# Layer-1 query statistics and rotary on the Vector engine: the query-square reduction split out and placed among the transposed-head copies

A Trainium2 kernel in raw Bass, reviewed for correctness before it was run.

## The reference

~~~python
import math
import jax, jax.numpy as jnp
from jax import lax
import numpy as np
D_MODEL = 1024
BATCH = 1
SEQ = 256
DEPTH = 2
CHUNK = 64
Q_BLOCK = 128
ROPE_THETA = 10000.0
EPS = 1e-6
A_HEADS = 4
A_HEAD_DIM = 64
A_V_DIM = 2 * A_HEAD_DIM
B_HEADS = 8
B_KV_HEADS = 2
B_HEAD_DIM = 64
WINDOW = 128
WINDOW_CHUNKS = WINDOW // CHUNK
A_Q = A_HEADS * 2 * A_HEAD_DIM
A_K = A_HEADS * 2 * A_HEAD_DIM
A_V = A_HEADS * A_V_DIM
B_Q = B_HEADS * B_HEAD_DIM
B_K = B_KV_HEADS * B_HEAD_DIM
B_V = B_KV_HEADS * B_HEAD_DIM
L0_IN = A_Q + A_K + A_V + B_Q + B_K + B_V
L0_OUT = A_V + B_Q
L0_SPLIT = (A_Q, A_Q + A_K, A_Q + A_K + A_V, A_Q + A_K + A_V + B_Q,
            A_Q + A_K + A_V + B_Q + B_K)
C_HEADS = 16
C_Q_RANK = 256
C_KV_RANK = 128
C_NOPE = 64
C_ROPE = 32
C_V = 64
C_QK = C_NOPE + C_ROPE
C_IN = C_Q_RANK + C_KV_RANK + C_ROPE
C_OUT = C_HEADS * C_V
D_FF = 2816
N_EXPERTS = 8
TOP_K = 2
D_FF_EXPERT = 3584
kernel_name = "hybrid_diff_swa_mla_moe_trunk"
def rms_norm(x, g):
    xf = x.astype(jnp.float32)
    y = xf * lax.rsqrt(jnp.mean(xf * xf, axis=-1, keepdims=True) + EPS)
    return (y * g.astype(jnp.float32)).astype(x.dtype)
def rope_tables(seq, dim):
    pos = jnp.arange(seq, dtype=jnp.float32)
    inv = ROPE_THETA ** (-jnp.arange(0, dim, 2, dtype=jnp.float32) / dim)
    ang = pos[:, None] * inv[None, :]
    return jnp.cos(ang), jnp.sin(ang)
def apply_rope(x, cos, sin):
    shape = (1, cos.shape[0]) + (1,) * (x.ndim - 3) + (cos.shape[1],)
    c = cos.reshape(shape).astype(x.dtype)
    s = sin.reshape(shape).astype(x.dtype)
    x1, x2 = jnp.split(x, 2, axis=-1)
    return jnp.concatenate([x1 * c - x2 * s, x2 * c + x1 * s], axis=-1)
def to_blocks(x):
    nb = x.shape[1] // Q_BLOCK
    x = x.reshape((x.shape[0], nb, Q_BLOCK) + x.shape[2:])
    return jnp.moveaxis(x, 1, 0)
def from_blocks(y):
    y = jnp.moveaxis(y, 0, 1)
    return y.reshape((y.shape[0], y.shape[1] * y.shape[2]) + y.shape[3:])
def chunk_causal_mask(block_idx, seq):
    q_chunk = (block_idx * Q_BLOCK + jnp.arange(Q_BLOCK)) // CHUNK
    k_chunk = jnp.arange(seq) // CHUNK
    return k_chunk[None, :] <= q_chunk[:, None]
def masked_softmax(s, mask):
    return jax.nn.softmax(jnp.where(mask, s, -jnp.inf), axis=-1)
def diff_attention(q, k, v, lam):
    scale = A_HEAD_DIM ** -0.5
    seq = k.shape[1]
    nb = seq // Q_BLOCK
    def one_block(args):
        b, qb = args
        s = jnp.einsum('bqhmd,bkhmd->bhmqk', qb, k).astype(jnp.float32) * scale
        p = masked_softmax(s, chunk_causal_mask(b, seq))
        w = p[:, :, 0] - lam * p[:, :, 1]
        return jnp.einsum('bhqk,bkhd->bqhd', w.astype(v.dtype), v)
    return from_blocks(lax.map(one_block, (jnp.arange(nb), to_blocks(q))))
def swa_sink_attention(q, k, v, sinks):
    B, S, _, D = q.shape
    nb = S // Q_BLOCK
    G = B_HEADS // B_KV_HEADS
    scale = B_HEAD_DIM ** -0.5
    qb = q.reshape(B, nb, Q_BLOCK, B_KV_HEADS, G, D)
    def band(t):
        tp = jnp.pad(t, ((0, 0), (Q_BLOCK, 0), (0, 0), (0, 0)))
        tb = tp.reshape(B, nb + 1, Q_BLOCK, B_KV_HEADS, D)
        return jnp.concatenate([tb[:, :-1], tb[:, 1:]], axis=2)
    kb, vb = band(k), band(v)
    q_pos = jnp.arange(S).reshape(nb, Q_BLOCK)
    k_pos = jnp.arange(nb)[:, None] * Q_BLOCK - Q_BLOCK + jnp.arange(2 * Q_BLOCK)[None, :]
    qc = (q_pos // CHUNK)[:, :, None]
    kc = (k_pos // CHUNK)[:, None, :]
    mask = (k_pos >= 0)[:, None, :] & (kc <= qc) & (kc >= qc - WINDOW_CHUNKS)
    s = jnp.einsum('bnqhgd,bnkhd->bnhgqk', qb, kb).astype(jnp.float32) * scale
    s = jnp.where(mask[None, :, None, None], s, -jnp.inf)
    sink = sinks.astype(jnp.float32).reshape(1, 1, B_KV_HEADS, G, 1, 1)
    m = jnp.maximum(jnp.max(s, axis=-1, keepdims=True), sink)
    e = jnp.exp(s - m)
    p = e / (jnp.sum(e, axis=-1, keepdims=True) + jnp.exp(sink - m))
    out = jnp.einsum('bnhgqk,bnkhd->bnqhgd', p.astype(v.dtype), vb)
    return out.reshape(B, S, B_HEADS, D)
def dense_chunk_causal_attention(q, k, v, scale):
    seq = k.shape[1]
    nb = seq // Q_BLOCK
    def one_block(args):
        b, qb = args
        s = jnp.einsum('bqhd,bkhd->bhqk', qb, k).astype(jnp.float32) * scale
        p = masked_softmax(s, chunk_causal_mask(b, seq))
        return jnp.einsum('bhqk,bkhd->bqhd', p.astype(v.dtype), v)
    return from_blocks(lax.map(one_block, (jnp.arange(nb), to_blocks(q))))
def hybrid_a_b_mixer(h, w_in, a_q_norm, a_k_norm, a_lambda, a_subln,
                     b_q_norm, b_k_norm, b_sinks, w_out, cos, sin, layer):
    B, S, _ = h.shape
    z = h @ w_in
    aq, ak, av, bq, bk, bv = jnp.split(z, L0_SPLIT, axis=-1)
    aq = apply_rope(rms_norm(aq.reshape(B, S, A_HEADS, 2, A_HEAD_DIM), a_q_norm), cos, sin)
    ak = apply_rope(rms_norm(ak.reshape(B, S, A_HEADS, 2, A_HEAD_DIM), a_k_norm), cos, sin)
    av = av.reshape(B, S, A_HEADS, A_V_DIM)
    lam_init = 0.8 - 0.6 * math.exp(-0.3 * layer)
    lf = a_lambda.astype(jnp.float32)
    lam = jnp.exp(jnp.sum(lf[0] * lf[1])) - jnp.exp(jnp.sum(lf[2] * lf[3])) + lam_init
    a_out = diff_attention(aq, ak, av, lam)
    a_out = rms_norm(a_out, a_subln) * (1.0 - lam_init)
    bq = apply_rope(rms_norm(bq.reshape(B, S, B_HEADS, B_HEAD_DIM), b_q_norm), cos, sin)
    bk = apply_rope(rms_norm(bk.reshape(B, S, B_KV_HEADS, B_HEAD_DIM), b_k_norm), cos, sin)
    bv = bv.reshape(B, S, B_KV_HEADS, B_HEAD_DIM)
    b_out = swa_sink_attention(bq, bk, bv, b_sinks)
    merged = jnp.concatenate([a_out.reshape(B, S, A_V), b_out.reshape(B, S, B_Q)], axis=-1)
    return merged @ w_out
def mla_mixer(h, w_in, q_lora_norm, kv_lora_norm, w_uq, w_ukv, q_norm, k_norm,
              w_out, cos, sin):
    B, S, _ = h.shape
    z = h @ w_in
    c_q, c_kv, k_rope = jnp.split(z, (C_Q_RANK, C_Q_RANK + C_KV_RANK), axis=-1)
    c_q = rms_norm(c_q, q_lora_norm)
    c_kv = rms_norm(c_kv, kv_lora_norm)
    q = (c_q @ w_uq).reshape(B, S, C_HEADS, C_QK)
    kv = (c_kv @ w_ukv).reshape(B, S, C_HEADS, C_NOPE + C_V)
    k_nope, v = jnp.split(kv, (C_NOPE,), axis=-1)
    k_r = jnp.broadcast_to(k_rope[:, :, None, :], (B, S, C_HEADS, C_ROPE))
    k = jnp.concatenate([k_nope, k_r], axis=-1)
    q = rms_norm(q, q_norm)
    k = rms_norm(k, k_norm)
    q = jnp.concatenate([q[..., :C_NOPE], apply_rope(q[..., C_NOPE:], cos, sin)], axis=-1)
    k = jnp.concatenate([k[..., :C_NOPE], apply_rope(k[..., C_NOPE:], cos, sin)], axis=-1)
    out = dense_chunk_causal_attention(q, k, v, C_QK ** -0.5)
    return out.reshape(B, S, C_OUT) @ w_out
def swiglu(h, w_gu, w_down):
    g, u = jnp.split(h @ w_gu, 2, axis=-1)
    return (jax.nn.silu(g) * u) @ w_down
def moe_swiglu(h, w_router, w_gu, w_down):
    logits = (h @ w_router).astype(jnp.float32)
    vals, idx = lax.top_k(logits, TOP_K)
    gates = jax.nn.softmax(vals, axis=-1)
    combine = jnp.sum(jax.nn.one_hot(idx, N_EXPERTS, dtype=jnp.float32) * gates[..., None], axis=-2)
    y = jnp.zeros_like(h)
    for e in range(N_EXPERTS):
        y = y + combine[..., e:e + 1].astype(h.dtype) * swiglu(h, w_gu[e], w_down[e])
    return y
def setup_inputs(seed: int = 0) -> dict:
    key = jax.random.key(seed)
    ks = jax.random.split(key, 32)
    def w(k, shape, fan_in):
        return jax.random.normal(k, shape, jnp.float32) * fan_in ** -0.5
    def gain(k, n):
        return 1.0 + 0.05 * jax.random.normal(k, (n,), jnp.float32)
    return {
        "x": jax.random.normal(ks[0], (BATCH, SEQ, D_MODEL), jnp.float32),
        "l0_norm_attn": gain(ks[1], D_MODEL),
        "l0_w_in": w(ks[2], (D_MODEL, L0_IN), D_MODEL),
        "l0_a_q_norm": gain(ks[3], A_HEAD_DIM),
        "l0_a_k_norm": gain(ks[4], A_HEAD_DIM),
        "l0_a_lambda": 0.1 * jax.random.normal(ks[5], (4, A_HEAD_DIM), jnp.float32),
        "l0_a_subln": gain(ks[6], A_V_DIM),
        "l0_b_q_norm": gain(ks[7], B_HEAD_DIM),
        "l0_b_k_norm": gain(ks[8], B_HEAD_DIM),
        "l0_b_sinks": 0.5 * jax.random.normal(ks[9], (B_HEADS,), jnp.float32),
        "l0_w_out": w(ks[10], (L0_OUT, D_MODEL), L0_OUT),
        "l0_norm_ffn": gain(ks[11], D_MODEL),
        "l0_ffn_w_gu": w(ks[12], (D_MODEL, 2 * D_FF), D_MODEL),
        "l0_ffn_w_down": w(ks[13], (D_FF, D_MODEL), D_FF),
        "l1_norm_attn": gain(ks[14], D_MODEL),
        "l1_c_w_in": w(ks[15], (D_MODEL, C_IN), D_MODEL),
        "l1_c_q_lora_norm": gain(ks[16], C_Q_RANK),
        "l1_c_kv_lora_norm": gain(ks[17], C_KV_RANK),
        "l1_c_w_uq": w(ks[18], (C_Q_RANK, C_HEADS * C_QK), C_Q_RANK),
        "l1_c_w_ukv": w(ks[19], (C_KV_RANK, C_HEADS * (C_NOPE + C_V)), C_KV_RANK),
        "l1_c_q_norm": gain(ks[20], C_QK),
        "l1_c_k_norm": gain(ks[21], C_QK),
        "l1_c_w_out": w(ks[22], (C_OUT, D_MODEL), C_OUT),
        "l1_norm_ffn": gain(ks[23], D_MODEL),
        "l1_router": w(ks[24], (D_MODEL, N_EXPERTS), D_MODEL),
        "l1_exp_w_gu": w(ks[25], (N_EXPERTS, D_MODEL, 2 * D_FF_EXPERT), D_MODEL),
        "l1_exp_w_down": w(ks[26], (N_EXPERTS, D_FF_EXPERT, D_MODEL), D_FF_EXPERT),
    }
def reference(x, l0_norm_attn, l0_w_in, l0_a_q_norm, l0_a_k_norm, l0_a_lambda, l0_a_subln,
              l0_b_q_norm, l0_b_k_norm, l0_b_sinks, l0_w_out, l0_norm_ffn, l0_ffn_w_gu,
              l0_ffn_w_down, l1_norm_attn, l1_c_w_in, l1_c_q_lora_norm, l1_c_kv_lora_norm,
              l1_c_w_uq, l1_c_w_ukv, l1_c_q_norm, l1_c_k_norm, l1_c_w_out, l1_norm_ffn,
              l1_router, l1_exp_w_gu, l1_exp_w_down):
    seq = x.shape[1]
    cos64, sin64 = rope_tables(seq, A_HEAD_DIM)
    cos32, sin32 = rope_tables(seq, C_ROPE)
    for layer in range(DEPTH):
        if layer % 2 == 0:
            h = rms_norm(x, l0_norm_attn)
            x = x + hybrid_a_b_mixer(h, l0_w_in, l0_a_q_norm, l0_a_k_norm, l0_a_lambda,
                                     l0_a_subln, l0_b_q_norm, l0_b_k_norm, l0_b_sinks,
                                     l0_w_out, cos64, sin64, layer)
            h = rms_norm(x, l0_norm_ffn)
            x = x + swiglu(h, l0_ffn_w_gu, l0_ffn_w_down)
        else:
            h = rms_norm(x, l1_norm_attn)
            x = x + mla_mixer(h, l1_c_w_in, l1_c_q_lora_norm, l1_c_kv_lora_norm, l1_c_w_uq,
                              l1_c_w_ukv, l1_c_q_norm, l1_c_k_norm, l1_c_w_out, cos32, sin32)
            h = rms_norm(x, l1_norm_ffn)
            x = x + moe_swiglu(h, l1_router, l1_exp_w_gu, l1_exp_w_down)
    return x
_drawn_inputs = setup_inputs
def setup_inputs(seed=0):
    import zlib
    import numpy as np
    out = dict(_drawn_inputs(seed))
    spreads = {}
    factors = {'l0_b_q_norm': 4.691,
     'l0_b_k_norm': 4.711,
     'l0_b_sinks': 8.0,
     'l1_c_q_lora_norm': 3.955,
     'l1_c_kv_lora_norm': 3.08,
     'l1_c_q_norm': 8.0,
     'l1_c_k_norm': 4.146}
    for name, (base, spread) in spreads.items():
        noise = np.random.default_rng([zlib.crc32(name.encode()), seed]).standard_normal(out[name].shape)
        drawn = base * np.exp(spread * noise) if base else spread * noise
        out[name] = __import__('jax').numpy.asarray(drawn.astype(out[name].dtype))
    for name, factor in factors.items():
        out[name] = (out[name] * factor).astype(out[name].dtype)
    return out
~~~

## The kernel before

This version failed with a data race:

~~~text
RaceCondition: Single-core race (core 0)
READ(arena2) without proper synchronization with prior op WRITE(arena2) which is DVE instruction #405, but this READ is only synchronized with DVE instructions through #402.
Prior Instruction I-8392 : DVE TensorCopy wait:S[qk_transposed]>=16 out=[dt.float32@arena2_set+3072:[[8192, 96], [256, 4], [1, 128]]] in=[dt.float32@PS_set+1536:[[4096, 96], [1, 512]]]  update:S[qkT_copied]++1
Current Instruction I-8394 : DVE TensorReduce wait:S[q_squared]>=2 out=[dt.float32@stat_set+118:[[136, 128], [1, 16]]] in=[dt.float32@arena2_set+2560:[[8192, 128], [96, 16], [1, 96]]] op=AluOpType.add axis=AxisListType.X  update:S[dve_step]++1
~~~

Parts that the change does not touch are left out, as marked.

~~~python
import math
import numpy as np
import concourse.bass as bass
from concourse import mybir
from contextlib import ExitStack
P = 128
D = 1024
SEQ = 256
NT = SEQ // P
KC = D // P
CHUNK = 64
EPS = 1e-6
A_HEADS, A_MAPS, HD, A_VD = 4, 2, 64, 128
B_HEADS, B_KV = 8, 2
ZA_Q, ZA_K, ZA_V = 0, 512, 1024
ZB_Q, ZB_K, ZB_V = 1536, 2048, 2176
L0_IN = 2304
N_QK_A, N_QK_B = 16, 10
C_HEADS, C_NOPE, C_ROPE, C_V = 16, 64, 32, 64
C_QK = C_NOPE + C_ROPE
C_QR, C_KVR = 256, 128
C_IN = C_QR + C_KVR + C_ROPE
FF = 2816
NE, FFE = 8, 3584
LAM_INIT = 0.8 - 0.6 * math.exp(-0.3 * 0)
NEG = -1.0e30
COLS = 512
RING = 6
SLOTS = 3
PIECE = 2048
# ... lines 31 to 39 left out
LATE = SLOTS
# ... lines 41 to 45 left out
UQ = dense_pieces("w_uq", C_QR, C_HEADS * C_QK)
UKV = [("w_ukv", 0, 0, 1, 2048)]
# ... lines 48 to 59 left out
FFN = ffn_pieces()
FFN_CHUNKS = -(-FF // COLS)
def transposes_act(k, c1):
    return k + 1 < FFN_CHUNKS and c1 == (2 if k + 2 == FFN_CHUNKS else 4)
GROUP = 32
SETS = 3
CHUNKS_DN = 4
# ... lines 67 to 74 left out
EXP = expert_order()
NU = len(EXP)
HOMES = 15
LOOP_HOMES = 14
NG = 3
CAP = NG * GROUP
GROUPS_AT = (3, 2, 3, 3, 2, 3, 3, 2)
RANK_AT = (4, 0, 1, 5, 2, 3, 6)
PASSES = 3
# ... lines 84 to 86 left out
TRANSFERS = [1] * NU
SLOT0 = [GROUP * sum(GROUPS_AT[:i]) for i in range(NE + 1)]
RUNS = ((0, 1), (1, 2), (2, 4), (4, 5), (5, 7), (7, 8))
BLOCK0 = (0, 128, 256, 384, 512, 608, SLOT0[NE])
SCATTER_AT = {2: 0, 3: 1, 5: 2, 6: 3, 7: 4}
MARKS = NT * len(RUNS)
GATHER_AT = {0: (1, 3), 2: (3, 5), 4: (5, 7), 6: (7, 8)}
GATHERS = {0: (0, 1)} | {i0: (i0, i1) for i0, i1 in GATHER_AT.values()}
# ... lines 95 to 122 left out
STREAM = IN0 + OUT0 + FFN + IN1 + UKV + UQ + OUT1
FILL = (3, 1)
SCAT_BANKS = (3, 4, 5, 7)
ADD_BANKS = (3, 4, 5, 7)
LAST_BANKS = (0, 1, 2, 6)
SLAB = 16512
HI_AHEAD, LO_AHEAD = 4, 5
U0 = len(STREAM)
HOME_OF = [14] + [(U0 - RING + i) % RING for i in range(RING)]
# ... lines 132 to 140 left out
X_FFN = 12
X_NORM2 = X_FFN + NT * FFN_CHUNKS
X_LORA = X_NORM2 + 4
X_MERGE1 = X_LORA + 2
X_NORM3 = X_MERGE1 + 4
X_ACT = NT * FFN_CHUNKS
MAIN_LANDED = [sum(TRANSFERS[k % NU] for k in range(h, NE * NU, HOMES)) for h in range(HOMES)]
F_OUT0, F_UP, F_FFN, F_IN1, F_UKV, F_UQ, F_OUT1 = 1, 2, 3, 6, 7, 8, 9
GAIN_AT = {"w_in0": 0, "ffn_g": KC, "ffn_u": KC, "w_in1": 2 * KC, "w_uq": 4 * KC, "w_ukv": 4 * KC + 2}
G_MOE, N_GAINS = 3 * KC, 4 * KC + 3
R_NORM0, R_QK0, R_SUB, R_NORM1, R_NORM2, R_LORA, R_KQ1, R_NORM3 = 0, 2, 10, 12, 14, 16, 18, 22
R_COLS = [1, 1] + [n for n in IN0_HEADS for _ in range(NT)] + [4, 4, 1, 1, 1, 1, 2, 2, 16, 16, 16, 16, 1, 1]
R_OFF = [sum(R_COLS[:i]) for i in range(len(R_COLS))]
def build(nc, A):
    f32, f32r, i32 = mybir.dt.float32, mybir.dt.float32r, mybir.dt.int32
    ALU, ACT, AX = mybir.AluOpType, mybir.ActivationFunctionType, mybir.AxisListType
    ctx = ExitStack()
    with ctx:
        def sb(name, shape, dt=f32):
            return ctx.enter_context(nc.sbuf_tensor(name, shape, dt))
        def sem(name):
            return ctx.enter_context(nc.semaphore(name))
# ... lines 163 to 245 left out
        rope_tmp = hflat[:, 1536:2048]
        q1 = (hflat[:, 0:1536], arena3[:, 1024:2560])
        tab0 = tabs[:, 0:1024].rearrange("p (k t c d) -> p k t c d", k=4, t=NT, c=2)
        tab1 = tabs[:, 0:512].rearrange("p (k t c) -> p k t c", k=2, t=NT)
        PS = ctx.enter_context(nc.psum_tensor("PS", [P, 8, COLS], f32))
        def bank(b):
# ... lines 252 to 283 left out
        evacuated = sem("evacuated")
        qk_normed = sem("qk_normed")
        qk_transposed = sem("qk_transposed")
        qkT_ready = sem("qkT_ready")
# ... lines 288 to 403 left out
        def _(pool):
# ... lines 405 to 421 left out
            def rsqrt(r):
                pool.wait_ge(ms_ready, r + 1)
                s = stat[:, R_OFF[r]:R_OFF[r] + R_COLS[r]]
                pool.tensor_tensor(s, s, neg_half[:, 0:R_COLS[r]], ALU.pow).then_inc(rstd_ready, 1)
            def build_tables(tab, g, half, lead, cos0):
                table = [rope[:, :, cos0 + j * half:cos0 + (j + 1) * half] for j in range(3)]
                for k in range(g.shape[1]):
                    c, s = tab(k)
                    if lead and k == 0:
                        link(pool.tensor_tensor(c[:, :, 0:lead], bc(g[:, 0, 0:lead], 1, NT), bc(g[:, 1, 0:lead], 1, NT),
                                                ALU.mult))
                    g0, g1 = g[:, k, lead:lead + half], g[:, k, lead + half:lead + 2 * half]
                    link(pool.tensor_tensor(c[:, :, lead:lead + half], bc(g0, 1, NT), table[0], ALU.mult))
                    link(pool.tensor_tensor(c[:, :, lead + half:lead + 2 * half], bc(g1, 1, NT), table[0], ALU.mult))
                    link(pool.tensor_tensor(s[:, :, half:2 * half], bc(g0, 1, NT), table[1], ALU.mult))
                    link(pool.tensor_tensor(s[:, :, 0:half], bc(g1, 1, NT), table[2], ALU.mult))
            rsqrt(R_NORM0)
            rsqrt(R_NORM0 + 1)
# ... lines 440 to 456 left out
            pool.wait_ge(lora_loaded, 32)
            build_tables(lambda k: (tab1[:, k, :, 0:96], tab1[:, k, :, 96:128]), raw_gains1, 16, 64, 96)
            pool.engine_nop().then_inc(tabs_built, 1)
            for r in range(R_LORA, R_KQ1):
                rsqrt(r)
            half = C_ROPE // 2
            for t in range(NT):
                pool.wait_ge(evacuated, 11 + t)
                pool.wait_ge(squared, 17 + t)
                kr, out, tmp = z1[:, t, C_QR + C_KVR:C_IN], k_rope[:, t, 0:32], k_rope[:, t, 32:64]
                cos, sin = tab1[:, 1, t, C_NOPE:C_QK], tab1[:, 1, t, 96:128]
                link(pool.tensor_tensor(tmp[:, 0:half], kr[:, half:], sin[:, 0:half], ALU.mult))
                link(pool.tensor_tensor(tmp[:, half:], kr[:, 0:half], sin[:, half:], ALU.mult))
                link(pool.tensor_tensor(out, kr, cos, ALU.mult))
                link(pool.tensor_tensor(out, out, tmp, ALU.add))
                pool.tensor_scalar(k_rope[:, t, 64:65], k_rope[:, t, 64:65], C_QK * EPS, None, ALU.add)\
                    .then_inc(key_rotated, 1)
            for r in range(R_KQ1, R_NORM3):
# ... lines 475 to 489 left out
        def _(a):
# ... lines 491 to 687 left out
            for t in range(NT):
# ... lines 689 to 691 left out
                else:
                    a.wait_ge(used, first(UKV) + 1)
                kb = k1[:, t, :].rearrange("p (s n) -> p s n", n=C_QK)
                o = R_OFF[R_LORA + t]
                for n in range(4):
                    src = bank(4 * t + n).rearrange("p (s n) -> p s n", n=C_NOPE + C_V)
                    a.activation(kb[:, 4 * n:4 * n + 4, 0:C_NOPE], src[:, :, 0:C_NOPE], ACT.Copy,
                                 scale=stat[:, o + 1:o + 2]).then_inc(k_ready, 1)
                a.wait_ge(k_ready, 4 * t + 4)
                if t:
                    a.wait_ge(ms_ready, R_KQ1 + 1)
                a.activation(k_sq.rearrange("p (s n) -> p s n", n=C_NOPE), kb[:, :, 0:C_NOPE], ACT.Square)\
                    .then_inc(squared, 1)
                if t == 0:
                    split_ahead(first(UKV))
            def query_copies(t):
# ... lines 708 to 713 left out
                for n in range(3):
                    a.activation(q1[t][:, n * COLS:(n + 1) * COLS], bank(4 * t + n), ACT.Copy,
                                 scale=stat[:, o:o + 1]).then_inc(q_evac, 1)
                a.wait_ge(q_evac, 3 * t + 3)
                if t:
                    a.wait_ge(ms_ready, R_KQ1 + NT + 1)
                a.activation(q_sq, q1[t], ACT.Square).then_inc(q_squared, 1)
            def last_values():
                vb = v1[:, 1, :].rearrange("p (s n) -> p s n", n=C_V)
                o = R_OFF[R_LORA + 1]
                for n in range(4):
                    src = bank(4 + n).rearrange("p (s n) -> p s n", n=C_NOPE + C_V)
                    ins = a.activation(vb[:, 4 * n:4 * n + 4, :], src[:, :, C_NOPE:], ACT.Copy,
                                       scale=stat[:, o + 1:o + 2])
                ins.then_inc(v_ready, 1)
# ... lines 729 to 731 left out
            for t in range(NT):
                for q, dst in enumerate((kT1, qT1)):
                    for g in range(3):
                        if t == 0 and q == 1 and g == 2:
                            a.wait_ge(ms_ready, R_KQ1 + 2 * NT)
                        copy_heads(8 + 8 * t + 4 * q + g, dst[0:C_QK, 4 * g:4 * g + 4, t * P:(t + 1) * P],
                                   bank(4 * t + g)[0:C_QK, :].rearrange("p (s n) -> p s n", s=4))
            attention(16, "C", [first(UQ) + i for i in range(len(UQ))])
            split_h(X_MERGE1)
# ... lines 741 to 845 left out
        def _(v):
# ... lines 847 to 887 left out
            def norm_mean(r, nsq, t):
                v.wait_ge(squared, nsq + t + 1)
                mean_square(r + t, 1.0 / D)
            def rotate(zt, nh, width, lead, half, cos, sin):
                s = zt.rearrange("p (s n) -> p s n", n=width)
                tmp = rope_tmp[:, 0:nh * 2 * half].rearrange("p (s n) -> p s n", n=2 * half)
                link(v.tensor_tensor(tmp[:, :, 0:half], s[:, :, lead + half:lead + 2 * half],
                                     bc(sin[:, 0:half], 1, nh), ALU.mult))
                link(v.tensor_tensor(tmp[:, :, half:2 * half], s[:, :, lead:lead + half],
                                     bc(sin[:, half:2 * half], 1, nh), ALU.mult))
                link(v.tensor_tensor(s, s, bc(cos, 1, nh), ALU.mult))
                return v.tensor_tensor(s[:, :, lead:], s[:, :, lead:], tmp, ALU.add)
# ... lines 900 to 1024 left out
                v.wait_ge(tabs_built, 1)
            def chunk_heads(t, q):
                n = IN0_ORDER[q]
                return z[:, t, n * COLS:n * COLS + IN0_HEADS[q] * HD]
            for i, (_, n, c0, c1, w) in enumerate(IN0):
                def task():
                    q = IN0_ORDER.index(n)
                    if q == 4:
                        return
                    nh = IN0_HEADS[q]
                    if q == 0:
                        early_values()
                    for t in range(NT):
                        r = R_QK0 + 2 * q + t
                        v.wait_ge(squared, 3 + 2 * q + t)
                        link(v.tensor_reduce(stat[:, R_OFF[r]:R_OFF[r] + nh],
                                             sq[:, t * COLS:t * COLS + nh * HD].rearrange("p (s n) -> p s n", n=HD),
                                             AX.X, ALU.add))
                        mean_square(r, 1.0 / HD)
                    for t in range(NT):
                        r = R_QK0 + 2 * q + t
                        link(rotate(chunk_heads(t, q), nh, HD, 0, HD // 2, tab0[:, tables[q], t, 0, :],
                                    tab0[:, tables[q], t, 1, :]))
                        v.wait_ge(rstd_ready, r + 1)
                        if q in (1, 3):
                            s = chunk_heads(t, q).rearrange("p (s n) -> p s n", n=HD)
                            v.tensor_tensor(s, s, bc(stat[:, R_OFF[r]:R_OFF[r] + nh], 2, HD), ALU.mult)\
                                .then_inc(qk_normed, 1)
                        else:
                            query_scale(t, 8 if q == 0 else 0, r, nh, HD ** -0.5)
                if 1 < i < len(IN0) - LATE:
                    split_ahead(i)
                if c1 == KC:
                    v.wait_ge(used, i + 1)
                    task()
            def copy_heads(i, dst, b):
                v.wait_ge(qk_transposed, i + 1)
                v.tensor_copy(dst, b).then_inc(qkT_copied, 1)
            for t in range(NT):
                for g in range(1, 4, 2):
                    m = min(4, 13 - 4 * g)
                    copy_heads(4 * t + g, qkT0[:, 4 * g:4 * g + m, t * P:(t + 1) * P],
                               bank(4 * t + g)[:, 0:m * P].rearrange("p (s n) -> p s n", s=m))
            v.wait_ge(lam_exp, 2)
            link(v.tensor_tensor(lam[:, 4:5], lam[:, 3:4], lam[:, 2:3], ALU.subtract))
            link(v.tensor_scalar(lam[:, 4:5], lam[:, 4:5], -LAM_INIT, None, ALU.add))
            attention(0, "AB", range(len(IN0) - LATE, len(IN0)))
            split_h(X_MERGE0)
            f0 = first(FFN)
            def halves1():
                split_half(X_NORM1, 0, 0, 2)
                split_half(X_NORM1 + 1, 1, 0, 3)
            residual(OUT0, F_OUT0, halves1)
            split_ahead(f0 - 2)
            split_half(X_NORM1 + 2, 0, 1, 2)
            split_half(X_NORM1 + 3, 1, 1, 3)
            for t in range(NT):
                norm_mean(R_NORM1, 12, t)
            split_ahead(f0 - 1)
            def silu_gate(k, t, w):
                v.wait_ge(sig_ready, 2 * k + t + 1)
                v.scalar_tensor_tensor(out=act[:, t, 0:w], in0=sig[:, t, 0:w], scalar=1.0, in1=bank(t)[:, 0:w],
                                       op0=ALU.add, op1=ALU.mult).then_inc(silu_step, 1)
            def silu_up(k, t, w):
                v.wait_ge(silu_step, 2 * k + t + 1)
                v.scalar_tensor_tensor(out=act[:, t, 0:w], in0=act[:, t, 0:w], scalar=ffn_scale[:, t, 1:2],
                                       in1=bank(2 + t)[:, 0:w], op0=ALU.mult, op1=ALU.mult).then_inc(act_ready, 1)
            for i, (name, k, c0, c1, w) in enumerate(FFN):
                def silus():
                    for t in range(NT):
                        silu_gate(k, t, w)
                        silu_up(k, t, w)
                def first_silus():
                    for t in range(NT):
                        silu_gate(k, t, w)
                    v.wait_ge(first_tile, F_UP)
                    silu_up(k, 0, w)
                    v.wait_ge(used, f0 + i + 1)
                    silu_up(k, 1, w)
                def split_act(kk, ww):
                    nj = ww // P
                    for t in range(NT):
                        s = (slice(None), slice(0, nj), slice(t * P, (t + 1) * P))
                        split_bank(X_FFN + 2 * kk + t, aT_lo[s], aT_hi[s],
                                   bank(2 + t)[:, 0:ww].rearrange("p (j n) -> p j n", j=nj))
                def acts():
                    split_act(k + 1, min(COLS, FF - (k + 1) * COLS))
                if name == "ffn_u" and c1 == KC and k:
                    after(f0 + i, silus)
                elif name == "ffn_u" and c1 == KC:
                    first_silus()
                    split_act(0, w)
                    split_ahead(f0 + i)
                elif name == "ffn_d" and transposes_act(k, c1):
                    after(f0 + i, acts)
                elif i + 1 < len(FFN):
                    after(f0 + i)
            def add_ffn(t, n):
                if t + n < 2:
                    v.wait_ge(first_tile, F_FFN + 2 * t + n)
                else:
                    v.wait_ge(used, f0 + len(FFN))
                add_residual(t, n, bank(4 + 2 * t + n))
            add_ffn(0, 0)
            add_ffn(0, 1)
            add_ffn(1, 0)
            split_half(X_NORM2, 0, 0, 0)
            split_half(X_NORM2 + 1, 0, 1, 1)
            add_ffn(1, 1)
            norm_mean(R_NORM2, 14, 0)
            split_half(X_NORM2 + 2, 1, 0, 2)
            split_half(X_NORM2 + 3, 1, 1, 3)
            norm_mean(R_NORM2, 14, 1)
            split_ahead(f0 + len(FFN) - 1)
            for t in range(NT):
                s = (slice(None), slice(0, 3), slice(t * P, (t + 1) * P))
                split_bank(X_LORA + t, hT_lo[s], hT_hi[s], bank(6 + t)[:, 0:3 * P].rearrange("p (c n) -> p c n", c=3))
                o = R_OFF[R_LORA + t]
                v.wait_ge(squared, 17 + t)
                link(v.tensor_scalar(stat[:, o:o + 1], stat[:, o:o + 1], 1.0 / C_QR, EPS, ALU.mult, ALU.add))
                v.tensor_scalar(stat[:, o + 1:o + 2], stat[:, o + 1:o + 2], 1.0 / C_KVR, EPS, ALU.mult, ALU.add)\
                    .then_inc(ms_ready, 1)
            for n in range(2):
                split_ahead(first(IN1) + n)
            v.wait_ge(tabs_built, 2)
            half = C_ROPE // 2
            def key_sums(t):
                r = R_KQ1 + t
                s = stat[:, R_OFF[r]:R_OFF[r] + C_HEADS]
                v.wait_ge(squared, 19 + t)
                v.wait_ge(key_rotated, t + 1)
                link(v.tensor_reduce(s, k_sq.rearrange("p (s n) -> p s n", n=C_NOPE), AX.X, ALU.add))
                v.tensor_scalar(s, s, k_rope[:, t, 64:65], 1.0 / C_QK, ALU.add, ALU.mult).then_inc(ms_ready, 1)
            def key_heads(t):
                r = R_KQ1 + t
                s = stat[:, R_OFF[r]:R_OFF[r] + C_HEADS]
                kb = k1[:, t, :].rearrange("p (s n) -> p s n", n=C_QK)
                v.wait_ge(rstd_ready, r + 1)
                v.tensor_tensor(kb[:, :, 0:C_NOPE], kb[:, :, 0:C_NOPE], bc(s, 2, C_NOPE), ALU.mult)
                v.tensor_tensor(kb[:, :, C_NOPE:], bc(k_rope[:, t, 0:C_ROPE], 1, C_HEADS), bc(s, 2, C_ROPE), ALU.mult)\
                    .then_inc(qk_normed, 1)
            def values(t):
                vb = v1[:, t, :].rearrange("p (s n) -> p s n", n=C_V)
                o = R_OFF[R_LORA + t]
                for n in range(4):
                    src = bank(4 * t + n).rearrange("p (s n) -> p s n", n=C_NOPE + C_V)
                    v.wait_ge(k_ready, 4 * t + n + 1)
                    ins = v.tensor_scalar(vb[:, 4 * n:4 * n + 4, :], src[:, :, C_NOPE:], stat[:, o + 1:o + 2], None,
                                          ALU.mult)
                ins.then_inc(v_copied, 1)
            def query_heads(t):
                r = R_KQ1 + NT + t
                v.wait_ge(q_squared, t + 1)
                link(v.tensor_reduce(stat[:, R_OFF[r]:R_OFF[r] + C_HEADS],
                                     q_sq.rearrange("p (s n) -> p s n", n=C_QK), AX.X, ALU.add))
                mean_square(r, 1.0 / C_QK)
                rotate(q1[t], C_HEADS, C_QK, C_NOPE, half, tab1[:, 0, t, 0:96], tab1[:, 0, t, 96:128])\
                    .then_inc(qk_normed, 1)
            def transposed_heads(t, q):
                g = 3
                copy_heads(8 + 8 * t + 4 * q + g, (kT1, qT1)[q][0:C_QK, 4 * g:4 * g + 4, t * P:(t + 1) * P],
                           bank(4 * t + g)[0:C_QK, :].rearrange("p (s n) -> p s n", s=4))
            for t in range(NT):
                v.wait_ge(rstd_ready, R_LORA + t + 1)
                if t == 0:
                    values(t)
                key_sums(t)
                if t == 0:
                    split_ahead(first(UKV))
            key_heads(0)
            query_heads(0)
            transposed_heads(0, 0)
            key_heads(1)
            transposed_heads(0, 1)
            query_heads(1)
            transposed_heads(1, 0)
            for t in range(NT):
                v.wait_ge(rstd_ready, R_KQ1 + NT + t + 1)
                query_scale(t, 0, R_KQ1 + NT + t, C_HEADS, C_QK ** -0.5)
            transposed_heads(1, 1)
            attention(16, "C", [first(UQ) + i for i in range(len(UQ))])
            split_h(X_MERGE1)
            def copy_half(g):
                v.wait_ge(transposed, X_NORM3 + 2 * g + 2)
                v.tensor_copy(x_cols[:, 4 * g:4 * g + 4, P:2 * P], bank(2 + g).rearrange("p (c n) -> p c n", c=4))\
                    .then_inc(x_copied_odd, 1)
            residual(OUT1, F_OUT1, lambda: copy_half(0))
            norm_mean(R_NORM3, 20, 0)
            copy_half(1)
            L = rt[:, 32:48]
            Lt = L.rearrange("p (t e) -> p t e", t=NT)
            norm_mean(R_NORM3, 20, 1)
            v.wait_ge(routed, 1)
            v.tensor_copy(logits_T, bank(4)[:, 0:SEQ]).then_inc(logits_out, 1)
            v.wait_ge(moe_loaded, 64)
            v.wait_ge(tabs_built, 3)
            v.wait_ge(folded, 1)
            v.wait_ge(rstd_ready, R_NORM3 + NT)
            o = R_OFF[R_NORM3]
            link(v.tensor_tensor(Lt, bank(5)[:, 0:NT * NE].rearrange("p (t e) -> p t e", t=NT),
                                 bc(stat[:, o:o + NT], 2, NE), ALU.mult))
            link(v.tensor_reduce(rt[:, 48:50], Lt, AX.X, ALU.max))
            v.tensor_tensor(rt[:, 16:32].rearrange("p (t e) -> p t e", t=NT), Lt, bc(rt[:, 48:50], 2, NE),
                            ALU.subtract).then_inc(router_step, 1)
            gt = rt[:, 64:192].rearrange("p (t e f) -> p t e f", t=NT, e=NE)
            eq = rt[:, 256:384].rearrange("p (t e f) -> p t e f", t=NT, e=NE)
            sel = rt[:, 192:208]
            gates = rt[:, 208:224]
            mine, others = bc(Lt, 3, NE), bc(Lt, 2, NE)
            link(v.tensor_tensor(gt, others, mine, ALU.is_gt))
            link(v.tensor_tensor(eq, others, mine, ALU.is_equal))
            link(v.tensor_tensor(eq, eq, bc(tie, 1, NT), ALU.mult))
            link(v.tensor_tensor(gt, gt, eq, ALU.add))
            link(v.tensor_reduce(sel.rearrange("p (t e) -> p t e", t=NT), gt, AX.X, ALU.add))
            v.tensor_scalar(sel, sel, 1.5, None, ALU.is_lt).then_inc(ranks_ready, 1)
            v.wait_ge(ranks_ready, 1)
            v.wait_ge(logit_exp, 1)
            gates3 = gates.rearrange("p (t e) -> p t e", t=NT)
            link(v.tensor_tensor(gates, rt[:, 0:16], sel, ALU.mult))
            link(v.tensor_reduce(rt[:, 52:54], gates3, AX.X, ALU.add))
            link(v.reciprocal(rt[:, 54:56], rt[:, 52:54]))
            link(v.tensor_tensor(gates3, gates3, bc(rt[:, 54:56], 2, NE), ALU.mult))
            slot = rt[:, 224:240]
            v.wait_ge(counted, 1)
            link(v.scalar_tensor_tensor(out=slot, in0=bank(6)[:, 0:16], scalar=1.0, in1=sel, op0=ALU.add, op1=ALU.mult))
            link(v.tensor_scalar(slot, slot, -1.0, None, ALU.add))
            def add_scattered(n, b, e=None):
                v.wait_ge(scattered, per(n + 1, e, 4))
                xs = x[:, n % 2, n % 4 // 2 * COLS:(n % 4 // 2 + 1) * COLS]
                v.tensor_tensor(xs, xs, bank(b), ALU.add).then_inc(scat_added, 1)
            sorted_slot, sorted_gates = rt[:, 440:456], rt[:, 456:472]
            ranks, cnt, over, ids = rt[:, 472:479], rt[:, 480:488], rt[:, 488:496], rt[:, 496:504]
            def mark_slots(i0, i1):
                n = GROUP * GROUPS_AT[i0]
                for t in range(NT):
                    v.tensor_tensor(packed[:, t, SLOT0[i0]:SLOT0[i1]].rearrange("p (e s) -> p e s", s=n),
                                    bc(iota[:, 0:n], 1, i1 - i0),
                                    bc(sorted_slot[:, 8 * t + i0:8 * t + i1], 2, n), ALU.is_equal)\
                        .then_inc(onehot_ready, 1)
            def gate_slots(i0, i1):
                n = GROUP * GROUPS_AT[i0]
                for t in range(NT):
                    s = (slice(None), t, slice(SLOT0[i0], SLOT0[i1]))
                    v.tensor_tensor(packed_gated[s].rearrange("p (e s) -> p e s", s=n),
                                    packed[s].rearrange("p (e s) -> p e s", s=n),
                                    bc(sorted_gates[:, 8 * t + i0:8 * t + i1], 2, n), ALU.mult)\
                        .then_inc(onehot_ready, 1)
            def mark_slots_loop(p):
                for t in range(NT):
                    v.tensor_tensor(onehot[:, t, :, :], bc(iota[:, 0:CAP], 1, NE),
                                    bc(sorted_slot[:, 8 * t:8 * t + NE], 2, CAP), ALU.is_equal)\
                        .then_inc(onehot_ready, 1)
                v.wait_ge(onehot_ready, 2 * MARKS + 4 * (p - 1) + 2)
                for t in range(NT):
                    v.tensor_tensor(onehot_gated[:, t, :, :], onehot[:, t, 0:NE, :],
                                    bc(sorted_gates[:, 8 * t:8 * t + 8], 2, CAP), ALU.mult).then_inc(onehot_ready, 1)
            slot_te = slot.rearrange("p (t e) -> p t e", t=NT)
            sorted_te = sorted_slot.rearrange("p (t e) -> p t e", t=NT)
            link(v.tensor_copy(sorted_te[:, :, 0:1], slot_te[:, :, 0:1]))
            mark_slots(0, 1)
            v.wait_ge(counted, 2)
            link(v.tensor_copy(cnt, bank(7)[:, 0:8]))
            M = NE - 1
            more = rt[:, 64:64 + M * M].rearrange("p (e f) -> p e f", e=M)
            same = rt[:, 256:256 + M * M].rearrange("p (e f) -> p e f", e=M)
            my_count, other_count = bc(cnt[:, 1:NE], 2, M), bc(cnt[:, 1:NE], 1, M)
            link(v.tensor_tensor(more, other_count, my_count, ALU.is_gt))
            link(v.tensor_tensor(same, other_count, my_count, ALU.is_equal))
            link(v.tensor_tensor(same, same, tie[:, 1:NE, 1:NE], ALU.mult))
            link(v.tensor_tensor(more, more, same, ALU.add))
            link(v.tensor_reduce(ranks, more, AX.X, ALU.add))
            perm = rt[:, 384:384 + M * M].rearrange("p (i e) -> p i e", i=M)
            link(v.tensor_tensor(perm, bc(ranks, 1, M), bc(rank_at, 2, M), ALU.is_equal))
            picked = rt[:, 256:256 + M * M].rearrange("p (i e) -> p i e", i=M)
            def pick(dst, src):
                link(v.tensor_tensor(picked, perm, bc(src, 1, M), ALU.mult))
                link(v.tensor_reduce(dst, picked, AX.X, ALU.add))
            pick(ids[:, 1:NE], names)
            v.tensor_copy(ids_i[0:1, 1:NE], ids[0:1, 1:NE]).then_inc(order_ready, 1)
            link(v.tensor_copy(over[:, 0:1], cnt[:, 0:1]))
            pick(over[:, 1:NE], cnt[:, 1:NE])
            link(v.tensor_tensor(over, over, caps, ALU.subtract))
            link(v.tensor_reduce(nmax[0:1, :], over[0:1, :], AX.X, ALU.max))
            link(v.tensor_scalar(nmax[0:1, :], nmax[0:1, :], 0.0, None, ALU.max))
            v.tensor_copy(nmax_i[0:1, :], nmax[0:1, :]).then_inc(flag_ready, 1)
            link(v.tensor_copy(sorted_gates.rearrange("p (t e) -> p t e", t=NT)[:, :, 0:1], gates3[:, :, 0:1]))
            for t in range(NT):
                pick(sorted_slot[:, 8 * t + 1:8 * t + NE], slot[:, 8 * t + 1:8 * t + NE])
                pick(sorted_gates[:, 8 * t + 1:8 * t + NE], gates[:, 8 * t + 1:8 * t + NE])
            for run in RUNS[1:]:
                mark_slots(*run)
            v.wait_ge(onehot_ready, MARKS)
            for run in RUNS:
                gate_slots(*run)
            act_of = (act_pair[0:64, :], act_pair[64:P, :], act_third[0:64, :])
            def expert(p, i, e, ng):
                gb = groups_before(p, i)
                hb = 4 * gb
                for k in range(SETS):
                    for g in range(ng + 1):
                        if g < ng:
                            v.wait_ge(gate_ready, per(hb + ng * k + g + 1, e, 4 * NG))
                            v.scalar_tensor_tensor(out=act_of[g], in0=gate[0:64, g, :], scalar=1.0, in1=PS[0:64, g, :],
                                                   op0=ALU.add, op1=ALU.mult).then_inc(half_silu, 1)
                        if g:
                            v.wait_ge(half_silu, per(hb + ng * k + g, e, 4 * NG))
                            v.scalar_tensor_tensor(out=act_of[g - 1], in0=act_of[g - 1], scalar=0.5,
                                                   in1=PS[64:P, g - 1, :], op0=ALU.mult, op1=ALU.mult)\
                                .then_inc(act_ready, 1)
                    if k == 0 and (p or i in SCATTER_AT):
                        for q in range(4):
                            add_scattered(scatters_before(p, i) + q, ADD_BANKS[q], e)
                for g in range(ng):
                    v.wait_ge(odd_copied, per(gb + g + 1, e, NG))
                    v.tensor_tensor(gate[0:64, g, :], gate[0:64, g, :], PS[0:64, g, :], ALU.add)\
                        .then_inc(set3_added, 1)
                for g in range(ng + 1):
                    if g < ng:
                        v.wait_ge(gate_ready, per(hb + ng * SETS + g + 1, e, 4 * NG))
                        v.scalar_tensor_tensor(out=aux[GROUP:64, g, :], in0=aux[0:GROUP, g, :], scalar=1.0,
                                               in1=gate[0:GROUP, g, :], op0=ALU.add, op1=ALU.mult)\
                            .then_inc(half_silu, 1)
                    if g:
                        v.wait_ge(half_silu, per(hb + ng * SETS + g, e, 4 * NG))
# ... lines 1349 to 1381 left out
        def _(pe):
# ... lines 1383 to 1427 left out
            def attention(s0, kind, between=None):
                def scores(i):
# ... lines 1430 to 1433 left out
                    for s in range(2):
                        p = 2 * (i % 4) + s
                        for m in range(2):
# ... lines 1437 to 1440 left out
                            else:
                                q = qT1[0:C_QK, 2 * p + m, t * P:(t + 1) * P]
                                kk = kT1[0:C_QK, 2 * p + m, 0:nk]
                            ins = pe.matmul(bank(6 * (i % 2) + m)[:, s * SEQ:s * SEQ + nk], q, kk, start=True, stop=True)
                    ins.then_inc(scored, 1)
# ... lines 1446 to 1513 left out
            for t in range(NT):
                pe.wait_ge(qk_normed, 3 + t)
                for g in range(4):
                    for j in range(4 * g, min(4 * g + 4, 13)):
# ... lines 1518 to 1644 left out
            def transpose_heads1(t, src):
                for g in range(4):
                    for j in range(4):
                        hd = 4 * g + j
                        ins = pe.transpose(bank(4 * t + g)[0:C_QK, j * P:(j + 1) * P],
                                           src[:, hd * C_QK:(hd + 1) * C_QK], ident[:, :])
                    ins.then_inc(qk_transposed, 1)
            for t in range(NT):
                pe.wait_ge(qk_normed, 5 + 2 * t)
                pe.wait_ge(q_evac, 3 * t + 3)
                transpose_heads1(t, k1[:, t, :])
                pe.wait_ge(qk_normed, 6 + 2 * t)
                pe.wait_ge(qkT_ready, 7 + 6 * t)
                pe.wait_ge(qkT_copied, 5 + 2 * t)
                if t == 0:
                    transpose_heads1(t, q1[t])
            def last_heads():
                transpose_heads1(1, q1[1])
                pe.wait_ge(qkT_ready, 16)
                pe.wait_ge(qkT_copied, 8)
# ... lines 1665 to 1719 left out
            def scatter(weights, y, n, banks, halves=(0, 1)):
                for half in halves:
                    for t in range(NT):
                        pe.matmul(bank(banks[2 * half + t]), weights[0:n, t * P:(t + 1) * P],
                                  y[0:n, half * COLS:(half + 1) * COLS], start=True, stop=True).then_inc(scattered, 1)
            def scatter_block(b, banks, halves=(0, 1)):
                scatter(scatT_blocks[:, b, :], y_blocks[b % 2], BLOCK0[b + 1] - BLOCK0[b], banks, halves)
# ... lines 1727 to 1843 left out
            for i in range(NE):
                expert(0, i, None, GROUPS_AT[i], i == NE - 1)
            for half in range(2):
                pe.wait_ge(y_ready, 2 * groups_before(1, 0) - (0 if half else GROUPS_AT[-1]))
                scatter_block(5, LAST_BANKS, (half,))
            pe.wait_ge(flag_ready, 1)
            most = pe.value_load(nmax_i[0:1, 0:1], min_val=0, max_val=SEQ)
# ... lines 1851 to 1863 left out
_INS = ["x", "l0_a_q_norm", "l0_a_k_norm", "l0_a_lambda", "l0_a_subln", "l0_b_q_norm", "l0_b_k_norm", "l0_b_sinks",
# ... lines 1865 to 1910 left out
def kernel(**inputs):
# ... lines 1912 to 1922 left out
    for name, arr in data.items():
        arrays[f"in_{name}"] = arr
        A[name] = nc.dram_tensor(f"in_{name}", arr.shape, mybir.dt.from_np(arr.dtype), kind="ExternalInput").ap()
    A["out"] = nc.dram_tensor("out_0", data["x"].shape, mybir.dt.float32, kind="ExternalOutput").ap()
# ... lines 1927 to 1930 left out
~~~

## The change

The squares of the second query tile share SBUF with the last heads of the transposed queries. The change splits `query_heads` into `query_sums`, which reduces the squares and publishes the mean square, and a rotation-only `query_heads`. `query_sums(1)` is then issued before `transposed_heads(0, 1)`, so the squares are consumed before the Vector engine copies transposed query heads over them. The rotation keeps its place, so the copy still overlaps the remaining work.

~~~diff
--- before.py
+++ after.py
@@ -1171,16 +1171,17 @@
                     v.wait_ge(k_ready, 4 * t + n + 1)
                     ins = v.tensor_scalar(vb[:, 4 * n:4 * n + 4, :], src[:, :, C_NOPE:], stat[:, o + 1:o + 2], None,
                                           ALU.mult)
                 ins.then_inc(v_copied, 1)
-            def query_heads(t):
+            def query_sums(t):
                 r = R_KQ1 + NT + t
                 v.wait_ge(q_squared, t + 1)
                 link(v.tensor_reduce(stat[:, R_OFF[r]:R_OFF[r] + C_HEADS],
                                      q_sq.rearrange("p (s n) -> p s n", n=C_QK), AX.X, ALU.add))
                 mean_square(r, 1.0 / C_QK)
-                rotate(q1[t], C_HEADS, C_QK, C_NOPE, half, tab1[:, 0, t, 0:96], tab1[:, 0, t, 96:128])\
-                    .then_inc(qk_normed, 1)
+            def query_heads(t):
+                rotated = rotate(q1[t], C_HEADS, C_QK, C_NOPE, half, tab1[:, 0, t, 0:96], tab1[:, 0, t, 96:128])
+                return rotated.then_inc(qk_normed, 1)
             def transposed_heads(t, q):
                 g = 3
                 copy_heads(8 + 8 * t + 4 * q + g, (kT1, qT1)[q][0:C_QK, 4 * g:4 * g + 4, t * P:(t + 1) * P],
                            bank(4 * t + g)[0:C_QK, :].rearrange("p (s n) -> p s n", s=4))
@@ -1191,11 +1192,13 @@
                 key_sums(t)
                 if t == 0:
                     split_ahead(first(UKV))
             key_heads(0)
+            query_sums(0)
             query_heads(0)
             transposed_heads(0, 0)
             key_heads(1)
+            query_sums(1)
             transposed_heads(0, 1)
             query_heads(1)
             transposed_heads(1, 0)
             for t in range(NT):
~~~

## The check

The check is the build for the chip, then a run in the instruction-level simulator with its race detector on. The run must end, and the outputs must be finite and agree with the reference within bounds. The ways it can end:

A. it passes
B. a data race: two accesses to the same memory (SBUF, PSUM or DRAM) that nothing orders, a PSUM bank conflict among them
C. a semaphore race: a wait that different increments can meet, or an increment or clear that is not ordered with a wait and can change what the wait sees
D. deadlock or hang: instructions wait on each other for ever, whether the build finds the cycle, the simulator stops, or the run times out
E. NaN or inf turns up in an output or on the way
F. wrong values: finite, but they differ from the reference by more than the check allows
G. a read of memory that was never written or still holds another tile's data, or an access out of bounds
H. the build refuses the kernel: no space, an operand or instruction that the hardware rules do not allow, or a check of the builder such as low-precision accumulation
I. the chip stops the program with an error

## The review, before the run

**The overlap.** The report puts the copy's output at `arena2+3072` with four heads of stride 256. Its wait `qk_transposed>=16` is i = 8+4+3 = 15, which is `transposed_heads(0, 1)`. So `qT1` occupies arena2 columns 0 to 4095. `q_sq` is read at 2560 with 16×96 elements, so it covers 2560 to 4095. The reduce writes `stat+118`. The offsets sum to 70 at R_KQ1, so 118 is row R_KQ1+3, the second query tile. The old order overwrote part of the squares before reading them.

**New order on DVE.** The sequence is `key_heads(1)`, `query_sums(1)`, `transposed_heads(0, 1)`, `query_heads(1)`.
- The ACT Square write to `q_sq` is ordered before the reduce by `v.wait_ge(q_squared, t + 1)`.
- The reduce is wrapped in `link`, and the report shows it updating `dve_step`. The mean square and the later copy therefore follow its completion.
- The copy is also ordered after the ACT write, because DVE has already passed `q_squared>=2`.

**ACT's own writes into the overlap.** Groups 0 and 1 of `qT1` end at column 2047 and do not touch `q_sq`. Group 2 covers 2048 to 3071 and does. It is guarded by `a.wait_ge(ms_ready, R_KQ1 + 2 * NT)`, which is 22. The increments are 19 and 20 from the key sums, then 21 and 22 from the query sums. The 22nd follows the reduce of tile 1. The second Square waits for 21, so it cannot overwrite tile 0's squares early.

**Semaphore counts.**
- `qk_normed`: four from layer 0, then 5, 6, 7, 8 from key 0, query 0, key 1, query 1. PE waits for `5 + 2t` and `6 + 2t`. The change does not alter this order.
- `qkT_copied`: four from layer 0, then 5 to 8. PE waits 5, 7 and finally 8.
- `qkT_ready`: PE waits 7, 13 and 16 against four plus three per ACT group set.
- `ms_ready` and `rstd_ready`: Pool still consumes rows in ascending order.

**Deadlock.** `query_sums(1)` now stands in front of `transposed_heads(0, 1)`, so the second Square must not need that copy. ACT issues both `query_copies` before its transposed-copy loop, judging by the code around the omitted lines. The second Square needs `ms_ready` 21, which comes from `query_sums(0)`. PE's query transposes for tile 0 need `qk_normed` 6, `qkT_ready` 7 and `qkT_copied` 5, all issued earlier on DVE or independent of it. ACT's wait for 22 is now met sooner. No cycle appears.

**Rotation.** `rope_tmp` is reused for tile 1 after tile 0's final add. The linked reduce and the copy's wait order that reuse. `q1[1]` was last read by the Square, already awaited through `q_squared`. `query_heads` returns the final add with one `qk_normed` increment, as before.

**What `ms_ready` 22 no longer implies.** It used to imply that copy (0, 1) had finished. Its visible consumers are Pool's rsqrt and ACT's group 2 copy, which reads bank 2 and writes other columns. Neither needs that copy. PE reuses bank 3 only after `qkT_copied>=7`.

**PSUM.** Tile 1 key and query transposes use banks 4 to 7. `last_heads` transposes after `qkT_ready` 13 and `qkT_copied` 7, then waits for 16 and 8 before returning. Each DVE copy waits for its own group's increment.

**Shapes and numerics.** Formulas, views and dtypes are unchanged. The reduce now sees intact squares.

**Least trusted place.** The region after the old failure point was not shown clean by the earlier run. ACT copies groups 0 to 2 of the last query tile, so it has only seen `qk_transposed` 23 when attention begins. PE may still be reading `q1[1]` columns 1152 to 1535 for group 3. If a probability buffer overlapped arena3 2176 to 2559, its first write would have to be ordered after that read. The buffer placement is in omitted lines and the change does not alter it.

Chances: A 0.73, B 0.16, C 0.01, D 0.03, E 0.01, F 0.04, G 0.01, H 0.01, I 0.00.

Forecast: A

## The result

The version passed the check. It also gave the right result on a Trainium2 chip.

## Why

**The reduce and the copy.** The failed run pins the conflict. Its copy writes four heads at `arena2_set+3072` with stride 256, waiting for `S[qk_transposed]>=16`. That is index 8+4+3 = 15, the call `transposed_heads(0, 1)`. The reduce reads 16×96 elements from `arena2_set+2560`, that is columns 2560 to 4095. It writes `stat_set+118`, and the row widths sum to 70 at `R_KQ1`, so this is the row of the second query tile. The copy lay across squares not yet summed.

The new order puts `query_sums(1)` before `transposed_heads(0, 1)`. The reduce waits with `v.wait_ge(q_squared, t + 1)`, so the Square has finished writing. The reduce is wrapped in `link`, and the report shows its `S[dve_step]++1`; the body of `link` is left out. The copy then comes after both the Square's write and the reduce's read.

The old fault was one of order, not of a missing wait. Making the old reduce wait for the copy would have ordered the pair reported, but the sums would then have read transposed queries wherever the copy had landed over the squares. That variant was not run.

**ACT's copy into the same columns.** Group 2 of the transposed queries covers columns 2048 to 3071 and runs on ACT. It was already guarded by `a.wait_ge(ms_ready, R_KQ1 + 2 * NT)`, which is 22. Key sums bring `ms_ready` to 19 and 20, query sums to 21 and 22, so the 22nd follows the reduce of tile 1. The group 3 copy, on DVE, had no such guard and relied on program order. The change corrects that order.

**Overlap that is new.** `ms_ready` now reaches 22 before DVE's group 3 copy instead of after it in program order. ACT's group 2 copy can therefore run beside that copy. They read banks 2 and 3, and write within columns 2048 to 3071 and 3072 to 4095, so they do not meet.

**No cycle.** `query_sums(1)` needs the second Square, which waits for `ms_ready` 21 by `a.wait_ge(ms_ready, R_KQ1 + NT + 1)`. The 21st increment comes from `query_sums(0)`, which stands earlier on DVE. Hoisting `query_sums(1)` above `query_sums(0)` would break this. DVE would stop at `q_squared` 2 while the only source of `ms_ready` 21 stood behind it on the same engine. That variant was not run.

**The rotation's scratch.** `rope_tmp` serves both tiles. The rotation of tile 0 ends with `qk_normed` 6. PE waits for that count before it transposes the tile 0 queries, and `transposed_heads(0, 1)` waits for those transposes. `query_heads(1)` still stands after that copy, so tile 0's last read of the scratch is over before tile 1 writes it.

**Counts.** `qk_normed` still rises in the order key 0, query 0, key 1, query 1, to 5, 6, 7 and 8, which matches PE's `5 + 2 * t` and `6 + 2 * t`. `qkT_copied` still goes 5 to 8 in the old order.

**Not settled.** The place where ACT issues `query_copies`, the bodies of `link` and `mean_square`, and the layout of the attention buffers are left out. That these hold rests on the pass. The failed run compared no values, so the damage done by the old order was not measured.

## On a chip

A pass in the simulator alone leaves open the real timing and what Vector instructions in a row see of each other's writes: the Trainium skill, "VectorE: DVE Perf Modes", says that an instruction reading what the one before it on that engine wrote can get stale data when no semaphore orders them. Here the reduce is wrapped in `link`, and the reported result on a Trainium2 chip was right; nothing shown says how many chip runs stand behind that.

## The review in hindsight

The forecast of A was right. The deciding step was working out from the report that the reduce covers columns 2560 to 4095 and the copy starts at 3072 inside them, and that offset 118 belongs to the row of the second tile. That showed the reduce had to come first, which the new order gives. The `ms_ready` counts of 21 and 22 then closed both ACT's own overlap and the suspicion of a cycle.

The failed report says that the reduce was "only synchronized with DVE instructions through #402", and the copy was #405. In the old version, then, program order alone stood between that copy and the reduce. The conclusion on `ms_ready` 22 stands, because no visible consumer of that count needs the copy.

The place named as least trusted, the read of `q1[1]` near the start of attention, raised no race in the run. Keeping 0.16 on B was fair with the buffer layout left out.

## What to carry to other kernels

When a race report names two instructions that share a reused buffer, first work out, from the printed offsets and from what the code keeps there, which one must come first; a wait that orders them the wrong way round can quiet the detector and leave wrong data. Where several engines write into a reused region, list every writer and find the guard for each: here ACT's group had a wait and DVE's group relied on program order. When an instruction is moved earlier, check that what it waits for does not depend on anything now behind it on the same engine, and that the semaphore it raises sooner was not also standing for the work it passed.
